# Attention stage: value-row projection overlapped with the first score tiles, with new PSUM banks and re-split loops on the tensor and scalar engines

A Trainium2 kernel in raw Bass, reviewed for correctness before it was run.

## The reference

~~~python
import math
import jax, jax.numpy as jnp
from jax import lax
import numpy as np
D_MODEL = 1024
BATCH = 1
SEQ = 256
DEPTH = 1
DEC_BATCH = 1
DEC_SEQ = 1024
PAST_LEN = 128
GRID_W = 64
RW_HEAD = 64
RW_HEADS = D_MODEL // RW_HEAD
RW_WIDTH = RW_HEADS * RW_HEAD
W_RANK = 64
A_RANK = 64
G_RANK = 128
DECAY_SCALE = math.exp(-0.5)
GN_EPS = 64e-5
ATT_HEAD = 128
ATT_Q_HEADS = D_MODEL // ATT_HEAD
ATT_KV_HEADS = 2
ATT_GROUP = ATT_Q_HEADS // ATT_KV_HEADS
ATT_Q = ATT_Q_HEADS * ATT_HEAD
ATT_KV = ATT_KV_HEADS * ATT_HEAD
Q_BLOCK = 128
ROPE_THETA = 10000.0
RMS_EPS = 1e-6
N_BRANCH = 2
D_FF = 4 * D_MODEL
LN_EPS = 1e-5
ALPHA = (2 * DEPTH) ** 0.25
BETA = (8 * DEPTH) ** -0.25
RW_SPLIT = [RW_WIDTH, RW_WIDTH, RW_WIDTH, 2 * W_RANK, 2 * A_RANK, G_RANK]
RW_COLS = sum(RW_SPLIT)
IN_SPLIT = [RW_COLS, ATT_Q, ATT_KV, ATT_KV, N_BRANCH * D_MODEL]
IN_COLS = sum(IN_SPLIT)
kernel_name = 'hybrid_rwkv7_axial_gqa_encoder'
def _offsets(sizes):
    out, acc = [], 0
    for s in sizes[:-1]:
        acc += s
        out.append(acc)
    return out
def _layernorm(x, g, b, eps):
    xf = x.astype(jnp.float32)
    mu = jnp.mean(xf, axis=-1, keepdims=True)
    var = jnp.mean(jnp.square(xf - mu), axis=-1, keepdims=True)
    return ((xf - mu) * lax.rsqrt(var + eps) * g + b).astype(x.dtype)
def _rmsnorm(x, g):
    xf = x.astype(jnp.float32)
    return (xf * lax.rsqrt(jnp.mean(xf * xf, axis=-1, keepdims=True) + RMS_EPS) * g).astype(x.dtype)
def _wkv_scan(r, w, kh, ak, v, kt, reverse):
    T, B, H, N = r.shape
    def step(S, inp):
        r_t, w_t, kh_t, ak_t, v_t, kt_t = inp
        sk = jnp.einsum('bhvk,bhk->bhv', S, kh_t)
        S = S * w_t[:, :, None, :] - sk[..., None] * ak_t[:, :, None, :] + v_t[..., None] * kt_t[:, :, None, :]
        return S, jnp.einsum('bhvk,bhk->bhv', S, r_t)
    S0 = jnp.zeros((B, H, N, N), jnp.float32)
    _, o = lax.scan(step, S0, (r, w, kh, ak, v, kt), reverse=reverse)
    return o
def _rwkv7_branch(z, mu_prev, mu_next, w0, w_up, a0, a_up, g_up, k_k, k_a, r_k, gn_g, gn_b):
    B, T, _ = z.shape
    H, N, C = RW_HEADS, RW_HEAD, RW_WIDTH
    f32 = jnp.float32
    z_prev = jnp.pad(z[:, :-1], ((0, 0), (1, 0), (0, 0)))
    z_next = jnp.pad(z[:, 1:], ((0, 0), (0, 1), (0, 0)))
    z = z + mu_prev * (z_prev - z) + mu_next * (z_next - z)
    r, k, v, wd, ad, gd = jnp.split(z, _offsets(RW_SPLIT), axis=-1)
    w_log = w0 + jnp.einsum('btdr,drc->btdc', jnp.tanh(wd.reshape(B, T, 2, W_RANK)), w_up)
    decay = jnp.exp(-DECAY_SCALE * jax.nn.sigmoid(w_log.astype(f32)))
    a = jax.nn.sigmoid((a0 + jnp.einsum('btdr,drc->btdc', ad.reshape(B, T, 2, A_RANK), a_up)).astype(f32))
    g = jnp.einsum('btr,rc->btc', jax.nn.sigmoid(gd), g_up)
    kf = k.astype(f32)
    kappa = (kf * k_k).reshape(B, T, 1, H, N)
    kappa_hat = kappa / jnp.maximum(jnp.sqrt(jnp.sum(kappa * kappa, axis=-1, keepdims=True)), 1e-12)
    k_tilde = (kf[:, :, None, :] * (1.0 + (a - 1.0) * k_a)).reshape(B, T, 2, H, N)
    ak = a.reshape(B, T, 2, H, N) * kappa_hat
    decay = decay.reshape(B, T, 2, H, N)
    r_h = r.astype(f32).reshape(B, T, H, N)
    v_h = v.astype(f32).reshape(B, T, H, N)
    tm = lambda u: jnp.moveaxis(u, 1, 0)
    r_t, v_t, kh_t = tm(r_h), tm(v_h), tm(kappa_hat[:, :, 0])
    o_f = _wkv_scan(r_t, tm(decay[:, :, 0]), kh_t, tm(ak[:, :, 0]), v_t, tm(k_tilde[:, :, 0]), False)
    o_b = _wkv_scan(r_t, tm(decay[:, :, 1]), kh_t, tm(ak[:, :, 1]), v_t, tm(k_tilde[:, :, 1]), True)
    o = jnp.moveaxis(o_f + o_b, 0, 1)
    o = _layernorm(o, gn_g.reshape(H, N), gn_b.reshape(H, N), GN_EPS)
    bonus = jnp.sum(r_h * jnp.sum(k_tilde, axis=2) * r_k.reshape(H, N), axis=-1, keepdims=True) * v_h
    return ((o + bonus).reshape(B, T, C) * g).astype(z.dtype)
def _axial_rope(T):
    rows = T // GRID_W
    row = jnp.repeat(jnp.arange(rows, dtype=jnp.float32), GRID_W)
    col = jnp.tile(jnp.arange(GRID_W, dtype=jnp.float32), rows)
    half = ATT_HEAD // 2
    inv = ROPE_THETA ** (-jnp.arange(0, half, 2, dtype=jnp.float32) / half)
    ang = jnp.stack([row[:, None] * inv, col[:, None] * inv], axis=1)
    ang = jnp.broadcast_to(ang[:, :, None, :], (T, 2, 2, half // 2)).reshape(T, ATT_HEAD)
    return jnp.cos(ang), jnp.sin(ang)
def _apply_rope(x, cos, sin):
    xs = x.reshape(x.shape[:-1] + (2, 2, ATT_HEAD // 4))
    rot = jnp.stack([-xs[..., 1, :], xs[..., 0, :]], axis=-2).reshape(x.shape)
    return (x * cos[None, :, None, :] + rot * sin[None, :, None, :]).astype(x.dtype)
def _attention_branch(q, k, v, q_norm, k_norm):
    B, T, _ = q.shape
    q = _rmsnorm(q.reshape(B, T, ATT_Q_HEADS, ATT_HEAD), q_norm)
    k = _rmsnorm(k.reshape(B, T, ATT_KV_HEADS, ATT_HEAD), k_norm)
    v = v.reshape(B, T, ATT_KV_HEADS, ATT_HEAD)
    cos, sin = _axial_rope(T)
    q = _apply_rope(q, cos, sin)
    k = _apply_rope(k, cos, sin)
    qb = q.reshape(B, T // Q_BLOCK, Q_BLOCK, ATT_KV_HEADS, ATT_GROUP, ATT_HEAD)
    qb = jnp.moveaxis(qb, 1, 0)
    scale = ATT_HEAD ** -0.5
    def block(qi):
        s = jnp.einsum('bqhgd,bkhd->bhgqk', qi, k).astype(jnp.float32) * scale
        p = jax.nn.softmax(s, axis=-1).astype(v.dtype)
        return jnp.einsum('bhgqk,bkhd->bqhgd', p, v)
    o = lax.map(block, qb)
    return jnp.moveaxis(o, 0, 1).reshape(B, T, ATT_Q)
def _encoder_layer(x, w_in, rw_mu_prev, rw_mu_next, rw_w0, rw_w_up, rw_a0, rw_a_up, rw_g_up,
                   rw_k_k, rw_k_a, rw_r_k, rw_gn_g, rw_gn_b, q_norm, k_norm,
                   w_proj_rwkv, w_proj_attn, w_out, ln1_g, ln1_b, w_ff1, w_ff2, ln2_g, ln2_b):
    B, T, D = x.shape
    z = jnp.einsum('btd,dc->btc', x, w_in)
    z_rw, q, k, v, gate_logits = jnp.split(z, _offsets(IN_SPLIT), axis=-1)
    o_rw = _rwkv7_branch(z_rw, rw_mu_prev, rw_mu_next, rw_w0, rw_w_up, rw_a0, rw_a_up, rw_g_up,
                         rw_k_k, rw_k_a, rw_r_k, rw_gn_g, rw_gn_b)
    o_att = _attention_branch(q, k, v, q_norm, k_norm)
    gates = jax.nn.sigmoid(gate_logits.astype(jnp.float32)).astype(x.dtype).reshape(B, T, N_BRANCH, D)
    merged = (gates[:, :, 0] * jnp.einsum('btc,cd->btd', o_rw, w_proj_rwkv)
              + gates[:, :, 1] * jnp.einsum('btc,cd->btd', o_att, w_proj_attn))
    mix = jnp.einsum('btd,de->bte', merged, w_out)
    h = _layernorm(ALPHA * x + mix, ln1_g, ln1_b, LN_EPS)
    ff = jnp.einsum('btf,fd->btd', jnp.square(jax.nn.relu(jnp.einsum('btd,df->btf', h, w_ff1))), w_ff2)
    return _layernorm(ALPHA * h + ff, ln2_g, ln2_b, LN_EPS)
def _trunk(x, params):
    h = x
    for l in range(DEPTH):
        h = _encoder_layer(h, *[p[l] for p in params])
    return h
def setup_inputs(seed: int = 0) -> dict:
    key = jax.random.key(seed)
    ks = iter(jax.random.split(key, 40))
    f32 = jnp.float32
    def nrm(shape, scale):
        return jax.random.normal(next(ks), shape, f32) * scale
    def unif(shape, lo, hi):
        return jax.random.uniform(next(ks), shape, f32, lo, hi)
    L, C, D = DEPTH, RW_WIDTH, D_MODEL
    return {
        'x_prompt': nrm((BATCH, SEQ, D), 1.0),
        'x_sample': nrm((DEC_BATCH, DEC_SEQ, D), 1.0),
        'w_in': nrm((L, D, IN_COLS), D ** -0.5),
        'rw_mu_prev': unif((L, RW_COLS), 0.0, 0.5),
        'rw_mu_next': unif((L, RW_COLS), 0.0, 0.5),
        'rw_w0': nrm((L, 2, C), 0.5) - 1.0,
        'rw_w_up': nrm((L, 2, W_RANK, C), 0.5 * W_RANK ** -0.5),
        'rw_a0': nrm((L, 2, C), 0.5),
        'rw_a_up': nrm((L, 2, A_RANK, C), 0.5 * A_RANK ** -0.5),
        'rw_g_up': nrm((L, G_RANK, C), G_RANK ** -0.5),
        'rw_k_k': 0.85 + nrm((L, C), 0.1),
        'rw_k_a': 1.0 + nrm((L, C), 0.1),
        'rw_r_k': nrm((L, C), 0.1),
        'rw_gn_g': 1.0 + nrm((L, C), 0.1),
        'rw_gn_b': nrm((L, C), 0.01),
        'q_norm': 1.0 + nrm((L, ATT_HEAD), 0.1),
        'k_norm': 1.0 + nrm((L, ATT_HEAD), 0.1),
        'w_proj_rwkv': nrm((L, C, D), BETA * C ** -0.5),
        'w_proj_attn': nrm((L, ATT_Q, D), BETA * ATT_Q ** -0.5),
        'w_out': nrm((L, D, D), BETA * D ** -0.5),
        'ln1_g': 1.0 + nrm((L, D), 0.1),
        'ln1_b': nrm((L, D), 0.01),
        'w_ff1': nrm((L, D, D_FF), BETA * D ** -0.5),
        'w_ff2': nrm((L, D_FF, D), BETA * D_FF ** -0.5),
        'ln2_g': 1.0 + nrm((L, D), 0.1),
        'ln2_b': nrm((L, D), 0.01),
    }
def reference(x_prompt, x_sample, w_in, rw_mu_prev, rw_mu_next, rw_w0, rw_w_up, rw_a0, rw_a_up,
              rw_g_up, rw_k_k, rw_k_a, rw_r_k, rw_gn_g, rw_gn_b, q_norm, k_norm,
              w_proj_rwkv, w_proj_attn, w_out, ln1_g, ln1_b, w_ff1, w_ff2, ln2_g, ln2_b):
    params = (w_in, rw_mu_prev, rw_mu_next, rw_w0, rw_w_up, rw_a0, rw_a_up, rw_g_up,
              rw_k_k, rw_k_a, rw_r_k, rw_gn_g, rw_gn_b, q_norm, k_norm,
              w_proj_rwkv, w_proj_attn, w_out, ln1_g, ln1_b, w_ff1, w_ff2, ln2_g, ln2_b)
    y_prompt = _trunk(x_prompt, params)
    y_sample = _trunk(x_sample, params)
    return (y_prompt, y_sample)
_drawn_inputs = setup_inputs
def setup_inputs(seed=0):
    import zlib
    import numpy as np
    out = dict(_drawn_inputs(seed))
    spreads = {}
    factors = {'rw_w0': 2.805,
     'rw_w_up': 8.0,
     'rw_a0': 2.978,
     'rw_a_up': 4.452,
     'rw_k_k': 22.137,
     'rw_k_a': 4.955,
     'rw_gn_g': 6.171,
     'rw_gn_b': 64.0,
     'q_norm': 8.0,
     'k_norm': 8.0,
     'w_proj_attn': 3.366,
     'ln1_b': 5.453,
     'ln2_b': 5.646}
    for name, (base, spread) in spreads.items():
        noise = np.random.default_rng([zlib.crc32(name.encode()), seed]).standard_normal(out[name].shape)
        drawn = base * np.exp(spread * noise) if base else spread * noise
        out[name] = __import__('jax').numpy.asarray(drawn.astype(out[name].dtype))
    for name, factor in factors.items():
        out[name] = (out[name] * factor).astype(out[name].dtype)
    return out
~~~

## The kernel before

This version passed the check below.

Parts that the change does not touch are left out, as marked.

~~~python
import math
from contextlib import ExitStack
import concourse.bass as bass
from concourse import mybir
F32 = mybir.dt.float32
ALU = mybir.AluOpType
ACT = mybir.ActivationFunctionType
AX = mybir.AxisListType
D = 1024
KT = D // 128
SEQ_S, SEQ_P = 1024, 256
T = SEQ_S + SEQ_P
SPANS = [(0, 512), (512, 512), (1024, 256)]
PAIRS = 8
CH = 64
GT = 4 * CH
NCH = T // CH
DECAY_SCALE = math.exp(-0.5)
GN_EPS, RMS_EPS, LN_EPS = 64e-5, 1e-6, 1e-5
ALPHA = 2 ** 0.25
QH, KVH, HD = 8, 2, 128
ATT_SCALE = HD ** -0.5
FFN = 8
B_R, B_K, B_V, B_LOW, B_Q, B_AK, B_AV, B_GATE = 0, 8, 16, 24, 27, 35, 37, 39
C_ID, C_PERM, C_ONES, C_BONES = 0, 128, 256, 384
C_MSK = 512
C_STR = C_MSK + 256
C_SEL = C_STR + 32
C_EPS = C_SEL + 2
C_ID64 = C_EPS + 4
C_CEN = C_ID64 + 64
NCONST = C_CEN + 64
(P_MP, P_MN, P_W0, P_A0, P_KK, P_KA, P_RK, P_GG, P_GB) = (0, 3, 6, 8, 10, 11, 12, 13, 14)
P_OM, P_OKA = 15, 18
NPAIR = 15
G_MP, G_MN, G_QK, G_L1G, G_L1B, G_L2G, G_L2B = 0, 3, 6, 16, 24, 32, 40
NGLOB = 48
G_OM = 48
# ... lines 39 to 64 left out
class Stage:
# ... lines 66 to 74 left out
    def sb(self, name, *shape):
        return self.ctx.enter_context(self.nc.sbuf_tensor(f"{self.tag}_{name}", list(shape), F32))
    def psum(self):
        return self.ctx.enter_context(self.nc.psum_tensor(f"{self.tag}_ps", [128, 8, 512], F32))
    def sem(self, name):
        self.used.append(self.nc.alloc_semaphore(f"{self.tag}_{name}"))
# ... lines 81 to 85 left out
class Late:
    def __init__(self, nc):
        def sem(name):
            return nc.alloc_semaphore(f"late_{name}")
# ... lines 90 to 93 left out
    def attention_stored(self, eng):
        eng.wait_ge(self.o_sent, 16 * (QH + KVH))
    def lower_stored(self, eng, n):
        eng.wait_ge(self.ld_sent, 16 * n)
# ... lines 98 to 104 left out
def set_of(ps, bank):
    return ps[:, bank:bank + 3, :].rearrange("p b n -> p (b n)")[:, 0:T]
def attention_stage(nc, hbm, xT, cst, glob, w, ahead, late):
    with Stage(nc, "at") as st:
        NH = QH + KVH
        HEADS = (*range(QH, NH), *range(QH))
        qk = st.sb("qk", 128, NH, T)
        p = [st.sb(f"p{i}", 128, SEQ_S) for i in range(2)]
        turned = st.sb("turned", 128, 2 * 8 * SEQ_S)
        v4 = st.sb("v4", 128, 32, HD)
        ot = st.sb("ot", 128, SEQ_S)
        cos, sin, sq, rt, zr, zq0, zq1 = (turned[:, T * i:T * i + T] for i in range(7))
        zq = [zq0, zq1]
        vt = turned[:, 7 * T:7 * T + 2 * T].rearrange("p (t c) -> p t c", c=KVH * HD)
        pT = [turned[:, 8 * SEQ_S * c:8 * SEQ_S * c + 8 * SEQ_S].rearrange("p (j t q) -> p j t q", t=8, q=32) for c in range(2)]
        mx, nm, rs, ri = (st.sb(n, 128, 2) for n in ("mx", "nm", "rs", "ri"))
        ps = st.psum()
        x_ready = [st.sem(f"x_ready{k}") for k in range(KT)]
        w_ready = st.sems("w_ready0 w_ready1 w_ready2")
        c_ready, tab_ready, om, zr_ready, first_ready = st.sems("c_ready tab_ready om zr_ready first_ready")
        z_ready, sq_done, zq_done, stat_ready, ln_done, rt_done, zn_done, cos_done, sin_done, head_done = st.sems(
            "z_ready sq_done zq_done stat_ready ln_done rt_done zn_done cos_done sin_done head_done")
        v_ready, v_done = st.sems("v_ready v_done")
        s_ready, mx_done, nm_done, exp_done, ri_done, p_done, turn_done = st.sems(
            "s_ready mx_done nm_done exp_done ri_done p_done turn_done")
        v_stored, v4_ready, part_done, o_dve, o_act = st.sems("v_stored v4_ready part_done o_dve o_act")
        o_sent = late.o_sent
        ones = cst[:, C_ONES:C_ONES + 128]
        NG = QH + KVH
        TILES = [(h, 128 * i, 0, SEQ_S) for h in range(QH) for i in range(8)]
        TILES += [(h, SEQ_S + 128 * i, SEQ_S, SEQ_P) for h in range(QH) for i in range(2)]
        NT = len(TILES)
        PARTS = 7
        def z_bank(i):
            return 3 * (i % 2)
        def keys_of(t):
            return TILES[t][3]
        def scores_of(t):
            c = t % 2
            return ps[:, 2 * c:2 * c + 2, :].rearrange("p b n -> p (b n)")[:, 0:keys_of(t)]
        def blocks(g):
            return 32 if g < QH else 8
        def part(g, i):
            n = blocks(g)
            return range(n * i // PARTS, n * (i + 1) // PARTS)
        def values_of(g, i, j):
            at = j if g < QH else 8 * (g - QH) + j
            return v4[32 * i:32 * i + 32, at, :]
        def quarter(g, i):
            return ot[:, :].rearrange("p (t i q) -> p i t q", i=4, q=32)[:, i], ps[:, 4 + i, 0:256].rearrange("p (t q) -> p t q", q=32)
        block = st.block()
        @block.sync
        def _(sp):
            def load(i):
                sp.dma_start(w[:, i % 3, :], hbm["w_in"][B_Q + HEADS[i]]).then_inc(w_ready[i % 3], 16)
            sp.dma_start(w[:, 0, 0:128], hbm["w_in"][B_Q + HEADS[0]][:, 0:128]).then_inc(first_ready, 16)
            sp.dma_start(xT[:, 0, 0:512], hbm["xT"][0:128, 0:512]).then_inc(first_ready, 16)
            sp.dma_start(xT[:, 0, 512:T], hbm["xT"][0:128, 512:T]).then_inc(x_ready[0], 16)
            sp.dma_start(w[:, 0, 128:D], hbm["w_in"][B_Q + HEADS[0]][:, 128:D]).then_inc(w_ready[0], 16)
            for k in range(1, KT):
                sp.dma_start(xT[:, k, :], hbm["xT"][128 * k:128 * k + 128, :]).then_inc(x_ready[k], 16)
            load(1)
            sp.dma_start(cst[:, :], hbm["consts"]).then_inc(c_ready, 16)
            sp.dma_start(glob[:, 0:NGLOB], hbm["glob"]).then_inc(c_ready, 16)
            sp.dma_start(cos[:, :], hbm["cos"]).then_inc(tab_ready, 16)
            sp.dma_start(sin[:, :], hbm["sin"]).then_inc(tab_ready, 16)
            load(2)
            for i in range(NH):
                if i + 3 < NH:
                    sp.wait_ge(z_ready, i + 1)
                    load(i + 3)
                elif i + 3 - NH < 2:
                    j = i + 3 - NH
                    sp.wait_ge(z_ready, NH - 2 + j)
                    sp.dma_start(w[:, (NH + j) % 3, :], hbm["w_in"][B_AV + j]).then_inc(w_ready[(NH + j) % 3], 16)
                sp.wait_ge(zn_done, i + 1)
                after(sp, head_done, i)
                for a, b in ((0, 32), (32, 0), (64, 96), (96, 64)):
                    sp.dma_start(zr[a:a + 32, :], zq[i % 2][b:b + 32, :]).then_inc(zr_ready, 16)
            def spread(dst, tokens, kv):
                n = dst.stop - dst.start
                for i in range(4):
                    sp.dma_start(v4[32 * i:32 * i + 32, dst, :],
                                 hbm["vrow"][tokens:tokens + 32 * n, HD * kv:HD * kv + HD].rearrange("(j k) d -> k j d", k=32)).then_inc(v4_ready, 16)
            sp.wait_ge(v_done, T // 128)
            for c in range(2):
                sp.dma_start(w[:, c, :], hbm["w_in"][B_LOW + c]).then_inc(ahead[c], 16)
            sp.dma_start(hbm["vrow"].rearrange("(t p) c -> p t c", p=128), vt).then_inc(v_stored, 16)
            sp.wait_ge(v_stored, 16)
            spread(slice(0, 32), 0, 0)
            for g in range(NG):
                for i in range(PARTS):
                    if g in (QH // KVH - 1, QH - 1):
                        js = part(g, i)
                        if g == QH // KVH - 1:
                            sp.wait_ge(part_done, PARTS * g + i + 1)
                            spread(slice(js.start, js.stop), 32 * js.start, 1)
                        elif i == 3:
                            sp.wait_ge(part_done, PARTS * g + i + 1)
                            for kv in range(KVH):
                                spread(slice(8 * kv, 8 * kv + 8), SEQ_S, kv)
                sp.wait_ge(o_dve, 2 * g + 2)
# ... lines 207 to 209 left out
                else:
                    h = QH // KVH * (g - QH)
                    sp.dma_start(hbm["o_att"][:, h:h + 4, SEQ_S:T], ot[:, :].rearrange("p (h n) -> p h n", h=4)).then_inc(o_sent, 16)
        @block.tensor
        def _(pe):
            def stat(i, j):
                t0, n = SPANS[j]
                if j == 0:
                    pe.wait_ge(c_ready, 32)
                    pe.wait_ge(sq_done, i + 1)
                if 3 * i + j >= 2:
                    pe.wait_ge(ln_done, 3 * i + j - 1)
                pe.matmul(ps[:, 6 + (3 * i + j) % 2, 0:n], ones, sq[:, t0:t0 + n], start=True, stop=True).then_inc(stat_ready, 1)
            def head(i):
                if i:
                    pe.wait_ge(w_ready[i % 3], 16 * (i // 3) + 16)
                if i >= 2:
                    pe.wait_ge(zq_done, i - 1)
                    pe.wait_ge(sq_done, i - 1)
                if i == 0:
                    for k in range(KT):
                        if k == 0:
                            pe.wait_ge(first_ready, 32)
                        else:
                            pe.wait_ge(x_ready[k], 16)
                        if k == 1:
                            pe.wait_ge(w_ready[0], 16)
                        for j, (t0, n) in enumerate(SPANS):
                            if k == 0 and j == 1:
                                pe.wait_ge(x_ready[0], 16)
                            last = pe.matmul(ps[:, j, 0:n], w[:, 0, 128 * k:128 * k + 128], xT[:, k, t0:t0 + n],
                                             start=(k == 0), stop=(k == KT - 1))
                    last.then_inc(z_ready, 1)
                    return
                for j, (t0, n) in enumerate(SPANS):
                    for k in range(KT):
                        last = pe.matmul(ps[:, z_bank(i) + j, 0:n], w[:, i % 3, 128 * k:128 * k + 128], xT[:, k, t0:t0 + n],
                                         start=(k == 0), stop=(k == KT - 1))
                    if j == 2:
                        last.then_inc(z_ready, 1)
                    stat(i - 1, j)
            def value_rows(t):
                if t < 3:
                    pe.wait_ge(zq_done, NH - 1)
                    pe.wait_ge(sq_done, NH - 1)
                else:
                    pe.wait_ge(v_done, t - 2)
                c = NH % 3
                for k in range(KT):
                    last = pe.matmul(ps[:, t % 3, 0:KVH * HD], xT[:, k, 128 * t:128 * t + 128],
                                     w[:, c:c + 2, 128 * k:128 * k + 128], start=(k == 0), stop=(k == KT - 1))
                last.then_inc(v_ready, 1)
            def scores(t):
                h, t0, k0, nk = TILES[t]
                if t >= 2:
                    pe.wait_ge(exp_done, t - 1)
                for b in range(0, nk, 512):
                    n = min(512, nk)
                    last = pe.matmul(ps[:, 2 * (t % 2) + b // 512, 0:n], qk[:, h, t0:t0 + 128],
                                     qk[:, QH + h // (QH // KVH), k0 + b:k0 + b + n], start=True, stop=True)
                last.then_inc(s_ready, 1)
            def values(g, js):
                for j in js:
                    if j == 0:
                        pe.wait_ge(turn_done, 8 * g + 8)
                        pe.wait_ge(v4_ready, 64 * (1 if g < QH // KVH else 1 + PARTS if g < QH else 3 + PARTS))
                    for i in range(4):
                        if j == 0 and g:
                            pe.wait_ge((o_dve, o_act)[i // 2], 2 * g - 1 + i % 2)
                        last = pe.matmul(ps[:, 4 + i, 0:256], values_of(g, i, j), pT[g % 2][32 * i:32 * i + 32, j].rearrange("p t q -> p (t q)"),
                                         start=(j == 0), stop=(j == blocks(g) - 1))
                last.then_inc(part_done, 1)
            for i in range(NH):
                head(i)
            for t in range(T // 128):
                if t == 0:
                    for j in range(2):
                        pe.wait_ge(w_ready[(NH + j) % 3], 16 * ((NH + j) // 3) + 16)
                value_rows(t)
                if t < 3:
                    stat(NH - 1, t)
            pe.wait_ge(v_done, T // 128)
            pe.wait_ge(head_done, NH)
            scores(0)
            scores(1)
            for t in range(NT):
                if t + 2 < NT:
                    scores(t + 2)
                if t >= 8 and t % 8:
                    values(t // 8 - 1, part(t // 8 - 1, t % 8 - 1))
            for i in range(PARTS):
                values(NG - 1, part(NG - 1, i))
        @block.scalar
        def _(act):
            def logs(i, j):
                t0, n = SPANS[j]
                act.wait_ge(stat_ready, 3 * i + j + 1)
                if i and j == 0:
                    act.wait_ge(zn_done, i)
                act.activation(rt[:, t0:t0 + n], ps[:, 6 + (3 * i + j) % 2, 0:n], ACT.Ln, bias=cst[:, C_EPS:C_EPS + 1],
                               scale=D / HD).then_inc(ln_done, 1)
            def root(i):
                act.wait_ge(ln_done, 3 * i + 3)
                act.activation(rt[:, :], rt[:, :], ACT.Exp, scale=-0.5).then_inc(rt_done, 1)
            act.wait_ge(c_ready, 32)
            for i in range(NH):
                act.wait_ge(z_ready, i + 1)
                after(act, stat_ready, 3 * i)
                act.activation(sq[:, :], set_of(ps, z_bank(i)), ACT.Square).then_inc(sq_done, 1)
                if i < NH - 1:
                    for j in range(3):
                        logs(i, j)
                    root(i)
            for t in range(T // 128):
                act.wait_ge(v_ready, t + 1)
                act.activation(vt[:, t, :], ps[:, t % 3, 0:KVH * HD], ACT.Copy).then_inc(v_done, 1)
                if t < 3:
                    logs(NH - 1, t)
                if t == 2:
                    root(NH - 1)
            def exponents(t):
                c, n = t % 2, keys_of(t)
                act.wait_ge(nm_done, t + 1)
                if t >= 2:
                    act.wait_ge(turn_done, t - 1)
                act.activation(p[c][:, 0:n], scores_of(t), ACT.Exp, bias=nm[:, c:c + 1], scale=ATT_SCALE,
                               accum_out=rs[:, c:c + 1]).then_inc(exp_done, 1)
            def normalise(t):
                c, n = t % 2, keys_of(t)
                act.wait_ge(ri_done, t + 1)
                act.activation(p[c][:, 0:n], p[c][:, 0:n], ACT.Copy, scale=ri[:, c:c + 1]).then_inc(p_done, 1)
            def output(g):
                act.wait_ge(part_done, PARTS * g + PARTS)
                after(act, o_sent, 16 * g)
                for i in range(2, 4):
                    dst, src = quarter(g, i)
                    act.activation(dst, src, ACT.Copy).then_inc(o_act, 1)
            exponents(0)
            for t in range(NT):
                normalise(t)
                if t + 1 < NT:
                    exponents(t + 1)
                if t >= 16 and t % 8 == 0:
                    output(t // 8 - 2)
            for g in range(NG - 2, NG):
                output(g)
        @block.vector
        def _(dve):
            def head_sum(i):
                x = qk[:, HEADS[i], :]
                dve.wait_ge(zr_ready, 64 * i + 64)
                dve.tensor_tensor(zr[:, :], zr[:, :], sin[:, :], ALU.mult).then_inc(sin_done, 1)
                dve.wait_ge(sin_done, i + 1)
                dve.wait_ge(cos_done, i + 1)
                dve.tensor_tensor(x, x, zr[:, :], ALU.add).then_inc(head_done, 1)
            ch = Chain(dve, om)
            dve.wait_ge(c_ready, 32)
            ch.then(dve.tensor_tensor(glob[:, G_OM:G_OM + 3], glob[:, G_MP:G_MP + 3], glob[:, G_MN:G_MN + 3], ALU.add))
            ch.then(dve.tensor_scalar(glob[:, G_OM:G_OM + 3], glob[:, G_OM:G_OM + 3], -1.0, 1.0, ALU.mult, ALU.add))
            for i in range(NH):
                dve.wait_ge(z_ready, i + 1)
                dve.wait_ge(sq_done, i + 1)
                gcol = G_QK + (HEADS[i] >= QH)
                if i >= 2:
                    dve.wait_ge(head_done, i - 1)
                dve.tensor_scalar(zq[i % 2][:, :], set_of(ps, z_bank(i)), glob[:, gcol:gcol + 1], None, ALU.mult).then_inc(zq_done, 1)
                if i == 0:
                    dve.wait_ge(tab_ready, 32)
                else:
                    head_sum(i - 1)
                dve.wait_ge(rt_done, i + 1)
                dve.wait_ge(zq_done, i + 1)
                dve.tensor_tensor(zq[i % 2][:, :], zq[i % 2][:, :], rt[:, :], ALU.mult).then_inc(zn_done, 1)
                dve.wait_ge(zn_done, i + 1)
                dve.tensor_tensor(qk[:, HEADS[i], :], zq[i % 2][:, :], cos[:, :], ALU.mult).then_inc(cos_done, 1)
            head_sum(NH - 1)
            def maxima(t):
                c = t % 2
# ... lines 388 to 395 left out
            def turn(t):
                g, i, n = t // 8, t % 8, keys_of(t)
                dve.wait_ge(p_done, t + 1)
                if t == 8:
                    dve.wait_ge(v_stored, 16)
                if g >= 2 and i == 0:
                    dve.wait_ge(part_done, PARTS * (g - 1))
                dve.transpose(pT[g % 2][:, 0:n // 32, i, :], p[t % 2][:, 0:n].rearrange("p (j k) -> p j k", k=32)).then_inc(turn_done, 1)
# ... lines 404 to 411 left out
            maxima(1)
            for t in range(NT):
                turn(t)
                if t + 1 < NT:
                    reciprocals(t + 1)
                if t + 2 < NT:
                    maxima(t + 2)
                if t >= 16 and t % 8 == 0:
                    output(t // 8 - 2)
            for g in range(NG - 2, NG):
# ... lines 422 to 426 left out
def scaled_stage(nc, hbm, xT, cst, glob, low, pv, ring, ahead, late):
    with Stage(nc, "ra") as st:
        HC = NCH // 2
# ... lines 430 to 437 left out
        P = [st.sb(f"P{d}", 128, NCH, CH + 1) for d in range(2)]
        Q = [st.sb(f"Q{d}", 128, NCH, CH + 1) for d in range(2)]
# ... lines 440 to 442 left out
        KH, R = 2 * CH, 3 * CH
# ... lines 444 to 449 left out
        low_ready, low_done, free6, free7 = st.sems("low_ready low_done free6 free7")
        sq_done, ss_ready, ln_done, rs_done, scan_done, e_done = st.sems("sq_done ss_ready ln_done rs_done scan_done e_done")
        kh_done, bsum, bonus_ready, bonus_done, ub_done = st.sems("kh_done bsum bonus_ready bonus_done ub_done")
        l_done, l0_copied, chain = st.sems("l_done l0_copied chain")
# ... lines 454 to 456 left out
        USES = {6: ("w0", "w1", "w2", "L", "a0", "a1", "a2", "ss0", "ss2"), 7: ("w0", "w1", "w2", "a0", "a1", "a2", "ss1")}
        def used(bank, p, what):
            names = USES[bank]
            n = p * len(names) + names.index(what)
            return n if bank == 7 or (p == 0 and what in names[:4]) else n - 1
        def seg(x, j):
            t0, n = SPANS[j]
# ... lines 464 to 474 left out
        def _(sp):
# ... lines 476 to 496 left out
            for p in range(PAIRS + 1):
# ... lines 498 to 505 left out
                if p < PAIRS - 1:
                    sp.wait_ge(z_p[0], p + 1)
                    weights(0, p + 1)
                elif p == PAIRS - 1:
                    sp.wait_ge(z_p[0], PAIRS)
                    sp.dma_start(w[0][:, :], hbm["w_gate"][0]).then_inc(w_ready[0], 16)
# ... lines 512 to 519 left out
                if p < PAIRS - 1:
                    for c in (1, 2):
                        sp.wait_ge(z_p[c], p + 1)
                        weights(c, p + 1)
                elif p == PAIRS - 1:
                    sp.wait_ge(z_p[1], PAIRS)
                    sp.dma_start(w[1][:, :], hbm["w_gate"][1]).then_inc(w_ready[1], 16)
# ... lines 527 to 535 left out
        def _(pe):
# ... lines 537 to 549 left out
            def low_piece(p, which, j):
                t0, n = SPANS[j]
                after(pe, free6, used(6, p, "wa"[which] + str(j)))
                after(pe, free7, used(7, p, "wa"[which] + str(j)))
                if p == 0 and j == 0:
                    pe.wait_ge((l_tanh, l_mixed)[which], 1 + which)
                for d in range(2):
# ... lines 557 to 582 left out
            for p in range(PAIRS):
# ... lines 584 to 613 left out
                span(2, 0, 1)
                pe.wait_ge(sq_done, p + 1)
                square_sums(p, 6, 0)
                square_sums(p, 7, 1)
# ... lines 618 to 642 left out
        def _(act):
# ... lines 644 to 650 left out
            def scale_own(p, c, x, part):
# ... lines 652 to 654 left out
                if part == 0:
                    act.activation(x[:, 0:SEQ_S], ps[:, bank:bank + 2, :].rearrange("p b n -> p (b n)"), ACT.Copy,
                                   scale=s).then_inc(own[c], 1)
                else:
                    act.activation(x[:, SEQ_S:T], ps[:, bank + 2, 0:SEQ_P], ACT.Copy, scale=s).then_inc(own[c], 1)
            def logs(p, bank, j):
                act.wait_ge(ss_ready, 3 * p + j + 1)
                act.activation(seg(rs, j), ps[:, bank, 0:SPANS[j][1]], ACT.Ln).then_inc((free6, free7)[bank - 6], 1)
            def lower_out(p, d):
                act.wait_ge(l_done, 4 * p + 2 * d + 2)
                if p and d == 0:
                    act.wait_ge(ld_sent, 16 * p)
                bank = 6 if d or p == PAIRS - 1 else 3
                act.activation(ldst[:, 640 * d:640 * d + 640], ps[:, bank:bank + 2, :].rearrange("p b n -> p (b n)")[:, 0:640],
                               ACT.Copy, scale=-1.0).then_inc((l0_copied, l1_copied)[d], 1)
                if d:
                    act.wait_ge(l1_copied, p + 1)
                    act.sem_inc(free6, 1)
            late.attention_stored(act)
            for c in range(2):
                act.wait_ge(lz_ready, c + 1)
                act.activation(low[c][:, :], set_of(ps, 3 * c), ACT.Copy, scale=glob[:, G_OM + c:G_OM + c + 1]).then_inc(l_own, 1)
                if c == 0:
                    act.wait_ge(l_mixed, 1)
# ... lines 679 to 681 left out
            for p in range(PAIRS):
# ... lines 683 to 694 left out
                act.wait_ge(mix_p[0], p + 1)
                act.activation(tq[:, :], k[:, :], ACT.Square, scale=pcs[:, p, P_KK:P_KK + 1]).then_inc(sq_done, 1)
                sigmoids(p, 1, 0)
                after(act, ub_done, 24 * p)
# ... lines 699 to 831 left out
UCOLS = 8 * 6 * CH
POOL_COLS = 3 * UCOLS
# ... lines 834 to 843 left out
def gate_stage(nc, hbm, xT, cst, glob, ring, ahead, pool, ub_ready, late):
    with Stage(nc, "rg") as st:
# ... lines 846 to 860 left out
        NB = 2 * KT - 1
        def source(b):
            return hbm["w_gate"][b + 1]
        BATCH = ((0, 3), (3, 3), (6, 2))
        SLOTS = {}
# ... lines 866 to 871 left out
        ORDER = [piece for s in sorted(SLOTS) for piece in SLOTS[s]]
# ... lines 873 to 957 left out
        def _(act):
            def piece(at, b, kind, g):
                n, bank = rows_of(b), 6 + at % 2
                act.wait_ge(t_ready, at + 1)
                if kind == "fwd":
                    if b == 2 and g == 0:
                        act.wait_ge(t_copied, nth((0, "back", 15)) + 1)
                    act.activation(inv[b % 2][0:n, 4 * g:4 * g + 4].rearrange("p r q c -> p (r q c)"), ps[0:n, bank, :],
                                   ACT.Copy).then_inc(t_copied, 1)
                else:
                    if b and g % 8 == 0:
                        act.wait_ge(back_sent, 64 * b)
                    x = 4 * (g % 8)
                    act.activation(back[g // 8][:, 0:n, x:x + 4].rearrange("p u r -> p r u"),
                                   ps[:, bank, :].rearrange("p (r u) -> p r u", r=4)[:, :, 0:n], ACT.Copy).then_inc(t_copied, 1)
                    if g == 1:
                        act.wait_ge(inverted, b + 1)
                        act.activation(flip[0:n], inv[b % 2][0:n].rearrange("p r q c -> p c q r"), ACT.Copy).then_inc(flipped, 1)
            late.scaled_stored(act)
            at = 0
            for b in range(NB):
                for j in range(3):
                    if j == 2:
# ... lines 981 to 985 left out
                        else:
                            act.activation(gate[0][:, :], set_of(ps, 0), ACT.Copy, scale=glob[:, G_OM + 2:G_OM + 3]).then_inc(l_own, 1)
                            act.wait_ge(l_mixed, 1)
                            act.activation(gate[0][:, :], gate[0][:, :], ACT.Sigmoid).then_inc(gate_done, 1)
# ... lines 990 to 1035 left out
def state_stage(nc, hbm, cst, pv, oR, ring, ahead, pool, ub_ready, xT, oa_ready, late):
    with Stage(nc, "rc") as st:
        NSTEP = 2 * NCH
        U = 8
        ub = units_of(pool)
        SC = [st.sb(f"SC{i}", 128, U, 2, 2 * CH) for i in range(2)]
        KTt = [st.sb(f"KT{i}", 128, U, 2, CH) for i in range(2)]
        X = [st.sb(f"X{i}", 128, U, 2, CH) for i in range(2)]
        NF = st.sb("NF", 128, U, CH)
# ... lines 1045 to 1049 left out
        BB, UB, OB, CB = 0, 1, 2, 3
        ALTERNATE = (0, 4, 1, 5, 2, 6, 3, 7)
# ... lines 1052 to 1119 left out
        def _(pe):
            def scores(g, q):
                x = ub[g % 3]
                if q == 0:
# ... lines 1124 to 1156 left out
            for g in range(NSTEP):
# ... lines 1158 to 1174 left out
                if g + 1 < NSTEP:
                    if g:
                        pe.wait_ge(u_done, 2 * g)
                    else:
                        pe.wait_ge(v_done, 2)
                pe.wait_ge(s_done, 2 * g + 2)
                for u in range(U):
# ... lines 1182 to 1188 left out
                if g + 1 < NSTEP:
                    scores(g + 1, 1)
                pe.wait_ge(v_done, 2 * g + 2)
                pe.wait_ge(bd_ready, g + 1)
                if g:
# ... lines 1194 to 1210 left out
                if g + 1 < NSTEP:
                    scores(g + 1, 2)
                    pe.wait_ge(v_done, 2 * g + 4)
                pe.wait_ge(b_done, g + 1)
                pe.wait_ge(nf_done, 4 * g + 4)
# ... lines 1216 to 1227 left out
        def _(act):
            def transposes(g, q):
                n = 4 * g + q
                act.wait_ge(masked, n + 1)
                act.activation(KTt[g % 2][:, 2 * q:2 * q + 2, :, :], score_view(ps, q, 128, CH), ACT.Copy).then_inc(kt_done, 1)
            def evict(g):
                for h in range(2):
                    rows = slice(64 * h, 64 * h + 64)
                    act.activation(X[g % 2][rows, :, 1 - h, :], ps[rows, UB, :].rearrange("p (u n) -> p u n", n=CH),
                                   ACT.Copy).then_inc(v_done, 1)
            for q in range(4):
                act.wait_ge(sc_ready, q + 1)
# ... lines 1240 to 1242 left out
            for g in range(NSTEP):
                act.wait_ge(x_ready, g + 1)
                act.activation(Wt[:, :, :], ps[:, CB, 0:256].rearrange("p (u n) -> p u n", n=32), ACT.Copy, scale=-1.0).then_inc(w_done, 1)
                if g + 1 < NSTEP:
                    transposes(g + 1, 0)
# ... lines 1248 to 1252 left out
                act.wait_ge(b_ready, g + 1)
                act.activation(Bs[:, :, :], ps[:, BB, :].rearrange("p (u n) -> p u n", n=CH), ACT.Copy).then_inc(b_done, 1)
                if g + 1 < NSTEP:
                    transposes(g + 1, 2)
                act.wait_ge(u_ready, g + 1)
                act.activation(X[g % 2][0:64, :, 0, :], ps[0:64, UB, :].rearrange("p (u n) -> p u n", n=CH),
                               ACT.Copy, scale=-1.0).then_inc(u_done, 1)
                if g + 1 < NSTEP:
                    transposes(g + 1, 3)
# ... lines 1262 to 1355 left out
def merge_stage(nc, hbm, cst, xT, oR, merged, ring, ahead, oa_ready, pool, hold, wt_ready):
    with Stage(nc, "mg") as st:
# ... lines 1358 to 1404 left out
        def _(pe):
# ... lines 1406 to 1408 left out
            for i in range(2 * KT):
# ... lines 1410 to 1420 left out
                for j, (t0, n) in enumerate(SPANS):
# ... lines 1422 to 1430 left out
                    if i < KT:
                        if j == 0:
                            pe.wait_ge(sq_done, i + 1)
                        after(pe, ln_done, 3 * i + j)
                        piece(6, bones, sq, j, var_ready)
# ... lines 1436 to 1440 left out
        def _(act):
            for i in range(KT):
                if i:
                    act.wait_ge(var_ready, 3 * i)
                act.activation(sq[:, :], oR[:, i, :], ACT.Square).then_inc(sq_done, 1)
                for j, (t0, n) in enumerate(SPANS):
                    act.wait_ge(var_ready, 3 * i + j + 1)
                    if i and j == 0:
                        act.wait_ge(scaled, 3 * i)
                    act.activation(rt[:, t0:t0 + n], ps[:, 6, 0:n], ACT.Ln, bias=cst[:, C_EPS + 1:C_EPS + 2],
                                   scale=1.0 / CH).then_inc(ln_done, 1)
                    act.wait_ge(ln_done, 3 * i + j + 1)
                    act.activation(rt[:, t0:t0 + n], rt[:, t0:t0 + n], ACT.Exp, scale=-0.5).then_inc(rt_done, 1)
        @block.vector
# ... lines 1455 to 1503 left out
def tail_stage(nc, hbm, cst, glob, xT, merged, acc, ring, pool, hold, w_ready):
    with Stage(nc, "tl") as st:
        H, Q = T // 2, T // 4
# ... lines 1507 to 1531 left out
        LAST = 10 + 6 * (NF1 - 1)
        PAIRS_N = LAST + 4
# ... lines 1534 to 1582 left out
        ENDS = (3, 7, first_of(FFN) + 5, PAIRS_N - 1)
        PER = (8, 2, 2)
# ... lines 1585 to 1590 left out
        SUB, ADD, VAR, MUL = {8: 1, 2: 1}, {8: 1, 2: 1}, {8: 2, 2: 6}, {8: 3, 2: 7}
# ... lines 1592 to 1632 left out
        def _(pe):
# ... lines 1634 to 1697 left out
            pe.wait_ge(tot_done, N2H1 + 1)
            pe.wait_ge(ln_done, N2H1)
            for j in range(2):
                last = pe.matmul(ps[:, 6 + j, 0:Q], ones, tot[:, Q * j:Q * j + Q], start=True, stop=True)
# ... lines 1702 to 1704 left out
            for k in (0, 1, 4, 2, 5, 6):
# ... lines 1706 to 1709 left out
                else:
                    pe.wait_ge(sq_done, 8 * N2H1 + k + 1)
                for j in range(2):
                    last = pe.matmul(ps[:, j, 0:Q], ones, squares(N2H1, k)[:, Q * j:Q * j + Q], start=(k == 0), stop=(k == 6))
            last.then_inc(var_ready, 1)
        @block.scalar
        def _(act):
            def copy(n, b, c, ready, done):
                act.wait_ge(ready, n + 1)
                act.activation(cp[n % 2][:, c, :], bank(n, b), ACT.Copy).then_inc(done, 1)
            def square_relu(n, i, j, ready):
                x = hidden(n, i, j)
# ... lines 1722 to 1729 left out
            def root(q, source):
                act.wait_ge(var_ready, q + 1)
                if q:
                    act.wait_ge(scaled, 8 * q)
                act.activation(two(rstd[:, :]), source, ACT.Ln, bias=cst[:, C_EPS + 2:C_EPS + 3]).then_inc(ln_done, 1)
                act.wait_ge(ln_done, q + 1)
                act.activation(rstd[:, :], rstd[:, :], ACT.Exp, scale=-0.5).then_inc(r_done, 1)
            def square(q, k):
                act.wait_ge(centred, 8 * q + k + 1)
                act.activation(squares(q, k), rows(q, k), ACT.Square).then_inc(sq_done, 1)
            def affine(q, k):
                g, b = (G_L1G, G_L1B) if q < N2H0 else (G_L2G, G_L2B)
# ... lines 1742 to 1772 left out
        def _(gp):
# ... lines 1774 to 1800 left out
            def sum_squares(q, k):
                gp.wait_ge(sq_done, 8 * q + k + 1)
                if k:
                    after(gp, sq_summed, 7 * q + k - 1)
# ... lines 1805 to 1812 left out
            for n in range(PAIRS_N):
# ... lines 1814 to 1820 left out
                totals(n)
            gp.wait_ge(sq_done, 8 * N2H1 + 4)
            gp.tensor_tensor(squares(N2H1, 2), squares(N2H1, 2), squares(N2H1, 3), ALU.add).then_inc(gp_sums, 1)
        @block.vector
        def _(dve):
# ... lines 1826 to 1947 left out
            for k in range(KT):
                centre(N2H1, k)
            dve.wait_ge(sq_done, 8 * N2H1 + 8)
            dve.tensor_tensor(squares(N2H1, 6), squares(N2H1, 6), squares(N2H1, 7), ALU.add).then_inc(dve_sums, 1)
            for k in range(KT):
# ... lines 1953 to 1956 left out
def encoder_layer(nc, hbm):
    for name, shape in (("o_att", [128, KT, T]), ("vrow", [T, KVH * HD]), ("gates", [2 * KT, 128, T]), ("gd", [128, T]), ("bon", [PAIRS, 128, T]),
                        ("ub", [PAIRS, 2, 128, NCH, 5 * CH]), ("ld", [PAIRS, 128, 2 * NCH * 32]),
                        ("nb", [PAIRS, 2, 128, NCH * 32]), ("rb", [PAIRS, 2, 128, NCH * 32])):
        hbm[name] = nc.dram_tensor(name, shape, F32).ap()
    with ExitStack() as ctx:
        def sb(name, *shape):
            return ctx.enter_context(nc.sbuf_tensor(name, list(shape), F32))
# ... lines 1965 to 1968 left out
        ahead = [nc.alloc_semaphore(f"ahead{i}") for i in range(3)]
        ub_ready = [nc.alloc_semaphore(f"ub_ready{i}") for i in range(3)]
        wt_ready = [nc.alloc_semaphore(f"wt_ready{i}") for i in range(3)]
        oa_ready = nc.alloc_semaphore("oa_ready")
        late = Late(nc)
        attention_stage(nc, hbm, xT, cst, glob, ring, ahead, late)
        with ExitStack() as a:
            pv = a.enter_context(nc.sbuf_tensor("pv", [128, 2 * PAIRS * NCH], F32))
            with ExitStack() as b:
                low = [b.enter_context(nc.sbuf_tensor(f"low{i}", [128, T], F32)) for i in range(2)]
                scaled_stage(nc, hbm, xT, cst, glob, low, pv, ring, ahead, late)
            pool = a.enter_context(nc.sbuf_tensor("pool", [128, POOL_COLS], F32))
            gate_stage(nc, hbm, cst=cst, xT=xT, glob=glob, ring=ring, ahead=ahead, pool=pool, ub_ready=ub_ready, late=late)
            oR = a.enter_context(nc.sbuf_tensor("oR", [128, KT, T], F32))
            state_stage(nc, hbm, cst, pv, oR, ring, ahead, pool, ub_ready, xT, oa_ready, late)
            merged = a.enter_context(nc.sbuf_tensor("merged", [128, KT, T], F32))
            hold = a.enter_context(nc.sbuf_tensor("hold", [128, 4 * T], F32))
# ... lines 1986 to 2060 left out
def kernel(**inputs):
# ... lines 2062 to 2066 left out
    hbm = {name: nc.dram_tensor(f"in_{name}", a.shape, mybir.dt.from_np(a.dtype), kind="ExternalInput").ap()
           for name, a in arrays.items()}
    hbm["y"] = nc.dram_tensor("out_y", (D, T), F32, kind="ExternalOutput").ap()
# ... lines 2070 to 2074 left out
~~~

## The change

The ten value-row projections used to finish, evacuation included, before the first attention scores began. The change moves rows 3 to 9 into PSUM banks 4 to 6, so that banks 0 to 3 are free for scores after row 5 (`FIRST = 5`). TensorE then alternates the remaining rows with the first score tiles, and ScalarE evacuates those rows between its first softmax tiles. The wait for all evacuated rows moves from before the scores to the first `values` call, which reuses banks 4 to 7.

~~~diff
--- before.py
+++ after.py
@@ -134,10 +134,13 @@
         TILES = [(h, 128 * i, 0, SEQ_S) for h in range(QH) for i in range(8)]
         TILES += [(h, SEQ_S + 128 * i, SEQ_S, SEQ_P) for h in range(QH) for i in range(2)]
         NT = len(TILES)
         PARTS = 7
+        FIRST = 5
         def z_bank(i):
             return 3 * (i % 2)
+        def row_bank(t):
+            return t if t < 3 else 4 + t % 3
         def keys_of(t):
             return TILES[t][3]
         def scores_of(t):
             c = t % 2
@@ -251,13 +254,17 @@
             def value_rows(t):
                 if t < 3:
                     pe.wait_ge(zq_done, NH - 1)
                     pe.wait_ge(sq_done, NH - 1)
+                elif t < 6:
+                    pe.wait_ge(zq_done, NH)
+                    pe.wait_ge(sq_done, NH)
+                    pe.wait_ge(ln_done, 3 * NH)
                 else:
                     pe.wait_ge(v_done, t - 2)
                 c = NH % 3
                 for k in range(KT):
-                    last = pe.matmul(ps[:, t % 3, 0:KVH * HD], xT[:, k, 128 * t:128 * t + 128],
+                    last = pe.matmul(ps[:, row_bank(t), 0:KVH * HD], xT[:, k, 128 * t:128 * t + 128],
                                      w[:, c:c + 2, 128 * k:128 * k + 128], start=(k == 0), stop=(k == KT - 1))
                 last.then_inc(v_ready, 1)
             def scores(t):
                 h, t0, k0, nk = TILES[t]
@@ -269,8 +276,10 @@
                                      qk[:, QH + h // (QH // KVH), k0 + b:k0 + b + n], start=True, stop=True)
                 last.then_inc(s_ready, 1)
             def values(g, js):
                 for j in js:
+                    if j == 0 and g == 0:
+                        pe.wait_ge(v_done, T // 128)
                     if j == 0:
                         pe.wait_ge(turn_done, 8 * g + 8)
                         pe.wait_ge(v4_ready, 64 * (1 if g < QH // KVH else 1 + PARTS if g < QH else 3 + PARTS))
                     for i in range(4):
@@ -287,14 +296,17 @@
                         pe.wait_ge(w_ready[(NH + j) % 3], 16 * ((NH + j) // 3) + 16)
                 value_rows(t)
                 if t < 3:
                     stat(NH - 1, t)
-            pe.wait_ge(v_done, T // 128)
-            pe.wait_ge(head_done, NH)
-            scores(0)
-            scores(1)
+                if t == FIRST:
+                    pe.wait_ge(v_done, 3)
+                    pe.wait_ge(head_done, NH)
+                    scores(0)
+                    scores(1)
+                elif t > FIRST:
+                    scores(t - FIRST + 1)
             for t in range(NT):
-                if t + 2 < NT:
+                if T // 128 - FIRST <= t + 2 < NT:
                     scores(t + 2)
                 if t >= 8 and t % 8:
                     values(t // 8 - 1, part(t // 8 - 1, t % 8 - 1))
             for i in range(PARTS):
@@ -319,11 +331,13 @@
                 if i < NH - 1:
                     for j in range(3):
                         logs(i, j)
                     root(i)
-            for t in range(T // 128):
+            def row_out(t):
                 act.wait_ge(v_ready, t + 1)
-                act.activation(vt[:, t, :], ps[:, t % 3, 0:KVH * HD], ACT.Copy).then_inc(v_done, 1)
+                act.activation(vt[:, t, :], ps[:, row_bank(t), 0:KVH * HD], ACT.Copy).then_inc(v_done, 1)
+            for t in range(FIRST + 1):
+                row_out(t)
                 if t < 3:
                     logs(NH - 1, t)
                 if t == 2:
                     root(NH - 1)
@@ -348,8 +362,10 @@
             for t in range(NT):
                 normalise(t)
                 if t + 1 < NT:
                     exponents(t + 1)
+                if t + FIRST + 1 < T // 128:
+                    row_out(t + FIRST + 1)
                 if t >= 16 and t % 8 == 0:
                     output(t // 8 - 2)
             for g in range(NG - 2, NG):
                 output(g)
~~~

## The check

The check is the build for the chip, then a run in the instruction-level simulator with its race detector on. The run must end, and the outputs must be finite and agree with the reference within bounds. The ways it can end:

A. it passes
B. a data race: two accesses to the same memory (SBUF, PSUM or DRAM) that nothing orders, a PSUM bank conflict among them
C. a semaphore race: a wait that different increments can meet, or an increment or clear that is not ordered with a wait and can change what the wait sees
D. deadlock or hang: instructions wait on each other for ever, whether the build finds the cycle, the simulator stops, or the run times out
E. NaN or inf turns up in an output or on the way
F. wrong values: finite, but they differ from the reference by more than the check allows
G. a read of memory that was never written or still holds another tile's data, or an access out of bounds
H. the build refuses the kernel: no space, an operand or instruction that the hardware rules do not allow, or a check of the builder such as low-precision accumulation
I. the chip stops the program with an error

## The review, before the run

Constants: NH = 10, T // 128 = 10, FIRST = 5, NT = 80.

**PSUM banks of the value rows.** `row_bank` gives 0, 1, 2 for t = 0..2, then 4, 5, 6, 4, 5, 6, 4.
- Head 9 holds banks 3 to 5. Its readers are the Square and the `zq` multiply, and rows 3 to 5 wait for `zq_done` and `sq_done` ≥ NH. Safe.
- Bank 6 last held stat(9,1) and bank 7 stat(9,2). `pe.wait_ge(ln_done, 3 * NH)` covers both. Safe.
- Rows 6 to 9 wait for `v_done` ≥ 4, 5, 6, 7. Their banks' previous users are rows 3, 4, 5, 6. Safe.
- scores(0) and scores(1) take banks 0 to 3. Rows 0 to 2 are covered by `v_done` ≥ 3, and bank 3 by the earlier `zq_done`/`sq_done` waits. `head_done` ≥ NH covers `qk`. Safe.
- values(0) takes banks 4 to 7 after `v_done` ≥ 10. Safe.

**SBUF reuse.** `vt` is columns 8960 to 11519 of `turned`. Turns 0 to 7 write only columns 0 to 8191, and turn 8 waits for `v_stored`. The `w` reload and the `vrow` store still wait for `v_done` ≥ 10. Safe.

**Deadlock.** ScalarE runs `row_out` 0 to 5, then rows 6 to 9 at trips 0 to 3. Row 6 needs only `v_done` ≥ 4. scores(2) to scores(5) need `exp_done` ≥ 1 to 4, and each of those exponents precedes the row that could block it. No cycle found.

**Count of score tiles: the least trusted place.** The new prologue issues scores(0) and scores(1) at t = 5. It then issues `scores(t - FIRST + 1)` for t = 6, 7, 8, 9, which is scores 2, 3, 4, 5.

The main loop resumes with `if T // 128 - FIRST <= t + 2 < NT`, that is 5 <= t + 2. At t = 3 it issues scores(5) again. The prologue's last index is T // 128 - FIRST = 5, so the lower bound had to be strict.

No instruction stands between the two issues of scores(5) on TensorE. Trips 0 to 2 emit nothing, and `values` starts only at t = 9. The second issue waits only for `exp_done` ≥ 4, which the first issue already met.

- The second issue rewrites banks 2 and 3 while tile 5 is being consumed. The first issue's `s_ready` increment brings the count to 6, which is what tile 5's consumer needs if the omitted body of `maxima` waits for `s_ready` ≥ t + 1. VectorE then reads banks 2 and 3, with nothing ordering that read against the second set of matmuls.
- `exponents(5)` on ScalarE reads the same banks. It waits only for `nm_done` and `turn_done`, neither of which follows the second write.
- The overlap can be real in time. In the prologue TensorE does eight value matmuls before each score tile, so VectorE is probably already waiting for scores(5) when it lands. The Trainium skill's PSUM page says a TensorE write and a VectorE or ScalarE access to one bank and quadrant must be kept apart.
- From then on `s_ready` is one ahead. The second issue makes it 7, so `maxima(6)` no longer waits for scores(6). Every later tile's maximum, and the exponent behind it, loses its order against its own scores.

The rewritten data equals the old data, so values alone might survive near tile 5. Later tiles could read stale scores if TensorE falls behind. All `s_ready` increments come in order from one engine, so the complaint should be about memory, not about an ambiguous semaphore wait. The surplus increment cannot block a `wait_ge`.

**Shapes, layouts, numerics.** Operand shapes, dtypes and start/stop flags are unchanged. The row order on ScalarE (0 to 5, then 6 to 9) covers each row once, so `v_done` reaches exactly 10.

Chances: A 4%, B 86%, C 3%, D 2%, E 1%, F 2%, G 1%, H 1%, I 0%.

Forecast: B.

## The result

The version failed with a data race.

~~~text
PsumBankConflict: PSUM bank conflict (core 0): DVE READ(at_ps) and the earlier PE WRITE(at_ps) both use PSUM bank 2, partitions 0-31, and nothing orders them: the earlier instruction is PE instruction #363 and engine DVE is only synchronized with PE instructions through #362. Two engines may not access one 2048-byte PSUM bank within the same 32-partition quadrant at the same time, reads included and whether or not their bytes overlap (here partitions 0-127 on PE and 0-127 on DVE): the bank is one single-ported RAM per partition and the hardware does not arbitrate. On trn2 the NEFF runs to completion and NRT reports TRAINIUM_NC_ERROR_TYPE_PSUM_COLLISION (NRT_EXEC_COMPLETED_WITH_ERR, code 1004), a colliding read can return corrupted data and a colliding Activation or DVE write is mostly dropped; measured for every pairing of a PE write, an Activation read or write and a DVE read or write in one block, clean across quadrants and across banks. Order the two with a semaphore wait, or put them on different banks. (neuron-cc's scheduler fences such pairs, in a pass concourse does not run; Tile serializes the accesses to each PSUM bank.)
Prior Instruction I-704 :  PE Matmult wait:S[at_exp_done]>=4 out=[dt.float32@at_ps_set+1024:[[4096, 128], [1, 512]]] in=[dt.float32@at_qk_set+10240:[[12800, 128], [1, 512]], dt.float32@at_qk_set+640:[[12800, 128], [1, 128]]] start_tensor_calc=True stop_tensor_calc=True tile_size=(128, 128) tile_position=(0, 0) 
Current Instruction I-2820 : DVE TensorReduce wait:S[at_s_ready]>=6 out=[dt.float32@at_mx_set+1:[[2, 128], [1, 1]]] in=[dt.float32@at_ps_set+1024:[[4096, 128], [1, 1024]]] op=AluOpType.max axis=AxisListType.X  update:S[at_mx_done]++1
~~~

## The repair

A later version passed the same check. Against the failing version:

~~~diff
--- before.py
+++ after.py
@@ -299,19 +299,19 @@
                     stat(NH - 1, t)
                 if t == FIRST:
                     pe.wait_ge(v_done, 3)
                     pe.wait_ge(head_done, NH)
                     scores(0)
                     scores(1)
                 elif t > FIRST:
                     scores(t - FIRST + 1)
             for t in range(NT):
-                if T // 128 - FIRST <= t + 2 < NT:
+                if T // 128 - FIRST < t + 2 < NT:
                     scores(t + 2)
                 if t >= 8 and t % 8:
                     values(t // 8 - 1, part(t // 8 - 1, t % 8 - 1))
             for i in range(PARTS):
                 values(NG - 1, part(NG - 1, i))
         @block.scalar
         def _(act):
             def logs(i, j):
                 t0, n = SPANS[j]
~~~

## Why

**The fault.** Score tile 5 is issued twice. With `FIRST = 5` and `T // 128` = 10, the prologue issues scores(0) and scores(1) at t = 5. Its branch `elif t > FIRST:` / `scores(t - FIRST + 1)` then issues tiles 2, 3, 4 and 5 at t = 6 to 9. The main loop resumes under `if T // 128 - FIRST <= t + 2 < NT:`, which is 5 <= t + 2. That holds from trip t = 3, and `scores(t + 2)` there is scores(5) again.

Nothing else is emitted on TensorE between the two. Trips 0 to 2 fail the bound, and the `values` branch needs t >= 8.

**The message, decoded.** The prior instruction writes `at_ps_set+1024`, which is column 1024 and so bank 2 (512 fp32 per bank). Its operand `at_qk_set+640` is head 0, t0 = 640 = 128 * 5, so it belongs to tile 5. `at_qk_set+10240` is slot 10240 / 1280 = 8, the first key head. Its wait `exp_done >= 4` is `t - 1` for t = 5. It is therefore the first of tile 5's two matmuls.

The reader waits for `s_ready >= 6` and takes 1024 columns from bank 2 into `mx` column 1, so it is tile 5's maximum.

Each `scores` call adds one to `s_ready`. Tiles 0 to 4 make 5, and the first scores(5) makes 6 on its last matmul. The tool says VectorE is synchronised through PE instruction #362 and that the conflicting write is #363. So #362 is the last matmul of the first issue, and #363 opens the second.

The second issue's own wait, `exp_done >= 4`, had already been met by the first. It could therefore rewrite banks 2 and 3 while the maximum read them.

**Further damage from the same line, by the counts.** The second issue raises `s_ready` to 7. If `maxima(6)` waits for 7, as the `>= 6` for tile 5 implies, that wait is met before scores(6) has run. Each later maximum is off by one in the same way. `exponents(5)` also reads banks 2 and 3 after `nm_done`, which does not follow the second write. The message shows one conflict only, so neither consequence was observed.

**The repair.** One comparison changes: `T // 128 - FIRST < t + 2 < NT`. The main loop now starts at t + 2 = 6, at trip 4. The prologue covers tiles 0 to 5 and the loop 6 to 79, so all 80 are issued once and `s_ready` again equals the tile index plus one. This cures the fault: the duplicate write and the surplus increment are both gone, and no wait was added to hide them. The later version passed the same check.

**What has nothing to do with it.** The repair leaves alone `row_bank`, the `t < 6` waits with `ln_done`, the `v_done` wait moved into `values`, and the `row_out` split. All of these passed in that later version.

**Not settled.** The message shows missing order, not how the second write and the read fell in time. It does not show whether any output value would have been wrong.

## On a chip

It could do real harm. The Trainium skill's PSUM page records that a TensorE write overlapping a VectorE or ScalarE access to one bank and quadrant raises the collision error (status 1004) and can return wrong data to the reader, and the tool message says the same. By the code's counts, the surplus `s_ready` increment could also let later tiles read old scores; whether the accesses would overlap in time on a chip is not shown.

## The review in hindsight

The review named the fault, the line and the letter. The deciding step was listing the tile indices on both sides of the split: the prologue ends at scores(5), while the loop bound admits t + 2 = 5 at trip 3. It then checked that the second issue's `exp_done` wait was already met, so that wait could not supply the missing order.

It made its claim about VectorE conditional on the omitted body of `maxima` waiting for `s_ready` ≥ t + 1. The tool message confirms that wait with `at_s_ready` >= 6 on tile 5's reduction. The reported bank 2 is one of the two banks it named.

One step was looser than the rest. It argued the overlap "can be real in time" from eight value matmuls before each prologue score tile, which holds for tiles 2 to 5 but not for scores(1), which directly follows scores(0). The tool reports absent ordering, and no timing shown supports or refutes that estimate. The forecast did not depend on it.

## What to carry to other kernels

When the first trips of a loop are peeled into a prologue, write down the last index the prologue issues and the first index the loop issues, and check that they are adjacent and neither overlap nor leave a gap. A repeated issue is not harmless because it rewrites equal data: its write falls after the increment that the consumer waits for, and it puts the counting semaphore one ahead for every later tile. Check too whether the repeated instruction's own wait is already implied by an earlier wait on the same engine, since then it adds no order.
